# A change to a kernel

A Trainium2 kernel in raw Bass. Each change is traced through the code before it is run; then its result is given, and at the end why.

## The inputs

From the reference program:

~~~python
D_MODEL = 1024
BATCH = 1
SEQ = 512
DEPTH = 1
DEC_BATCH = 8
DEC_SEQ = 1
PAST_LEN = 4096
PAGE_SIZE = 128
HEAD_DIM = 64
N_HEADS_TOTAL = D_MODEL // HEAD_DIM
N_ATT_HEADS = N_HEADS_TOTAL // 2
N_RWKV_HEADS = N_HEADS_TOTAL - N_ATT_HEADS
ATT_WIDTH = N_ATT_HEADS * HEAD_DIM
RWKV_WIDTH = N_RWKV_HEADS * HEAD_DIM
DIL_PATTERNS = ((128, 1), (512, 4), (2048, 16))
MAX_WIN = max(w for w, _ in DIL_PATTERNS)
Q_BLOCK = 128
DECAY_LORA = max(32, int(round(1.8 * D_MODEL ** 0.5 / 32.0)) * 32)
AAA_LORA = max(32, int(round(1.8 * D_MODEL ** 0.5 / 32.0)) * 32)
GATE_LORA = max(32, int(round(0.6 * D_MODEL ** 0.8 / 32.0)) * 32)
D_FF = 256 * int(round(8 * D_MODEL / 3 / 256))
CONV_W = 3
LN_EPS = 1e-5
GN_EPS = 64e-5
ALPHA = (2.0 * DEPTH) ** 0.25
BETA = (8.0 * DEPTH) ** -0.25
RW_SPLITS = (RWKV_WIDTH, 2 * RWKV_WIDTH, 3 * RWKV_WIDTH, 3 * RWKV_WIDTH + DECAY_LORA, 3 * RWKV_WIDTH + DECAY_LORA + AAA_LORA)
IN_COLS = 3 * ATT_WIDTH + RW_COLS
~~~

The reference program's inputs, by name, type and shape:

~~~text
x_prompt: float32 [1, 512, 1024]
x_sample: float32 [8, 1, 1024]
cache_k_win: float32 [1, 8, 2048, 8, 64]
cache_v_win: float32 [1, 8, 2048, 8, 64]
state_shift: float32 [1, 8, 1024]
state_wkv: float32 [1, 8, 8, 64, 64]
state_conv: float32 [1, 8, 2, 2816]
w_in: float32 [1, 1024, 3360]
mu_shift: float32 [1, 1824]
w0: float32 [1, 512]
w_lora_up: float32 [1, 64, 512]
a0: float32 [1, 512]
a_lora_up: float32 [1, 64, 512]
g_lora_up: float32 [1, 160, 512]
k_k: float32 [1, 512]
k_a: float32 [1, 512]
r_k: float32 [1, 8, 64]
gn_w: float32 [1, 512]
gn_b: float32 [1, 512]
w_out: float32 [1, 1024, 1024]
ln1_g: float32 [1, 1024]
ln1_b: float32 [1, 1024]
w_ffn_in: float32 [1, 1024, 5632]
conv_w: float32 [1, 3, 2816]
conv_b: float32 [1, 2816]
w_ffn_out: float32 [1, 2816, 1024]
ln2_g: float32 [1, 1024]
ln2_b: float32 [1, 1024]
~~~

## The kernel

This version passes the check below. Parts that the changes do not touch are left out, as marked.

~~~python
import math
from contextlib import ExitStack
import numpy as np
import concourse.bass as bass
from concourse import mybir
F32 = mybir.dt.float32
F32R = mybir.dt.float32r
ALU = mybir.AluOpType
ACT = mybir.ActivationFunctionType
AX = mybir.AxisListType.X
P = 128
D = 1024
T = 512
B = 8
HD = 64
H = 8
AW = H * HD
KT = D // P
# ... lines 19 to 22 left out
TB = T // P
CC = AW // P
XC = T + 2 * B
XH = XC // 2
TC = T + B
TH = TC // 2
ALPHA = 2.0 ** 0.25
# ... lines 30 to 33 left out
N_ATT = 3 * CC
RW_TILES = [24, 25, 26] + list(range(N_ATT, N_ATT + 3 * CC))
J_RS, J_KS, J_VS = 3, 3 + CC, 3 + 2 * CC
SLOTS = [("r", 0), ("r", J_KS), ("r", J_KS + 1), ("r", J_KS + 2), ("r", J_KS + 3), ("a", 0), ("a", 4), ("a", 8),
# ... lines 38 to 42 left out
IN_ORDER = [i if kind == "a" else RW_TILES[i] for kind, i in SLOTS]
N_IN = len(IN_ORDER)
J_WA, J_G = 0, 1
J_V, J_K, J_KK, J_R = (3 + i * CC for i in range(4))
N_RW = N_IN - N_ATT
# ... lines 48 to 60 left out
NPAR = N_RW + 7 * CC + 4 * KT + 4 * FT + 2 + 4
NSB = 3
NKV = 3
# ... lines 64 to 66 left out
S_TICK = 10
S_SHAPE = [S_TICK + TB * c for c in range(CC)]
S_VTOK = [10, 12, 16, 20]
CH = 64
NCH = T // CH
NLEV = 6
# ... lines 73 to 75 left out
C_KK = C_A0 + CC
C_KA = C_KK + CC
# ... lines 78 to 91 left out
def shape_constants():
# ... lines 93 to 103 left out
    lev = np.zeros((P, NLEV + 1, CH), np.float32)
    for l in range(NLEV):
# ... lines 106 to 108 left out
        lev[:, l] = (row % 2 == 1) & (at == row - 1)
# ... lines 110 to 116 stand in the diff
    c["abias"] = np.where(n > 0, np.log(np.maximum(n, 1)) - slope[:, None, None] * dist, NEG).astype(np.float32)
    far = np.full((NSB, P), -1)
# ... lines 119 to 133 left out
def layer(nc, a):
    perm = ExitStack()
    def sem(name):
        return perm.enter_context(nc.semaphore(name))
# ... lines 138 to 141 left out
    banks = perm.enter_context(nc.psum_tensor("banks", [P, 8, 512], F32))
# ... lines 143 to 146 left out
    par = sb(perm, "par", [P, NPAR])
# ... lines 148 to 151 left out
    mixa_hi = sb(perm, "mixa_hi", [P, CC, TC], F32R)
    mixa_lo = sb(perm, "mixa_lo", [P, CC, TC], F32R)
# ... lines 154 to 170 left out
    level = sb(mixer, "level", [P, NLEV + 1, CH])
    causal = sb(mixer, "causal", [P, 4 * CH])
    rw = sb(mixer, "rw", [P, N_RW + CC, XC])
# ... lines 174 to 176 left out
    aa = sb(mixer, "aa", [P, CC, XC])
# ... lines 178 to 182 left out
    gath = sb(mixer, "gath", [P, CC, 6, B])
    onemka = sb(mixer, "onemka", [P, CC])
    pa = ExitStack()
    x_hi = sb(pa, "x_hi", [P, KT, XC], F32R)
    x_lo = sb(pa, "x_lo", [P, KT, XC], F32R)
# ... lines 188 to 192 left out
    pre = sb(pa, "pre", [P, 2, XC + 4])
# ... lines 194 to 201 left out
    att = sb(pa, "att", [P, N_ATT, XC])
# ... lines 203 to 219 left out
    sprob = sb(pb2, "sprob", [P, NSB, B * H])
# ... lines 221 to 225 left out
    lower = sb(pb2, "lower", [P, H, 2, CH])
    xx = sb(pb2, "xx", [P, H, 2, CH])
    xf = sb(pb2, "xf", [P, H, CH])
    rhs2 = sb(pb2, "rhs2", [P, H, 2 * HD])
    atok = sb(pb2, "atok", [P, AW])
    ktok = sb(pb2, "ktok", [P, AW])
# ... lines 232 to 275 left out
    x_landed = [sem(f"x_landed{k}") for k in range(KT)]
# ... lines 277 to 286 left out
    const_landed = sem("const_landed")
# ... lines 288 to 291 left out
    x_hi_ready = sem("x_hi_ready")
    x_lo_ready = sem("x_lo_ready")
    in_copied = sem("in_copied")
    rw_ready = sem("rw_ready")
    pre_zero = sem("pre_zero")
# ... lines 297 to 306 left out
    a_mix_hi = sem("a_mix_hi")
# ... lines 308 to 320 left out
    s_pback = sem("s_pback")
    s_prob = sem("s_prob")
    s_pv = sem("s_pv")
    s_sum = sem("s_sum")
    s_mix_hi = sem("s_mix_hi")
# ... lines 326 to 329 left out
    lo_act = sem("lo_act")
# ... lines 331 to 342 left out
    ga_done = sem("ga_done")
# ... lines 344 to 351 left out
    y_rows_ps = sem("y_rows_ps")
# ... lines 353 to 355 left out
    bt_ps = sem("bt_ps")
    bt_done = sem("bt_done")
# ... lines 358 to 362 left out
    x0_done = sem("x0_done")
# ... lines 364 to 382 left out
    o_ps = sem("o_ps")
    z_ready = sem("z_ready")
# ... lines 385 to 389 left out
    gn_o = sem("gn_o")
# ... lines 391 to 396 stand in the diff
    n_root = sem("n_root")
# ... lines 398 to 416 left out
    N_CONST = 9
# ... lines 418 to 420 left out
        def own(signal):
            count[signal.name] = count.get(signal.name, 0) + 1
            engine.wait_ge(signal, count[signal.name])
# ... lines 424 to 431 left out
    def unit_of(x, u):
        return x[:, :, u * P:(u + 1) * P] if u < TB else x[:, :, T + 1:XC:2]
    def mixed(x, u):
# ... lines 435 to 440 stand in the diff
        return 2 + p if n == 0 else (2, 6)[p]
    @block.sync
    def _(sp):
        def weights(s):
            n = KT if s < N_IN else k_tiles(s - N_IN)
            if s >= 2:
# ... lines 447 to 449 left out
                else:
                    sp.wait_ge(w_late_ready, s - 1 - N_IN)
# ... lines 452 to 456 left out
        def keys_of(b):
            r = b % NKV
            sp.wait_ge(kv_zero, min(b, NKV - 1) + 1)
            if b >= NKV:
                sp.wait_ge(s_red, b - NKV + 1)
            rows = a["ck"][b].rearrange("r h d -> r (h d)")
            o = r * NSB * AW
            sp.dma_start(kv[:, o:o + AW], rows[PAST - P:PAST, :]).then_inc(kv_landed[r], 16)
            sp.dma_start(kv[0:96, o + AW:o + 2 * AW], rows[PAST - 512:PAST - 128:4, :]).then_inc(kv_landed[r], 16)
            sp.dma_start(kv[0:96, o + 2 * AW:o + 3 * AW], rows[0:PAST - 512:16, :]).then_inc(kv_landed[r], 16)
        def new_key(b):
            r = b % NKV
            o = r * NSB * AW
            sp.dma_start(kv[96:97, o + AW:o + 2 * AW], srow[b:b + 1, AW:2 * AW]).then_inc(kv_landed[r], 16)
        def query(b):
            if b >= 2:
                sp.wait_ge(s_prod, b - 1)
            sp.dma_start(qs[:, b % 2, :], a["q_rows"][b:b + 1, :].broadcast_to([P, AW])).then_inc(q_landed[b % 2], 16)
        def values_of(v):
            g, t = divmod(v, NSB)
            if v == 0:
                sp.wait_ge(s_red, B)
            if v >= 2:
                sp.wait_ge(s_pv, v - 1)
            for j in range(4):
                b = 4 * g + j
                rows = a["cv"][b].rearrange("r h d -> r (h d)")
                o = (v % 2) * 4 * AW + j * AW
                if t == 0:
                    sp.dma_start(kv[:, o:o + AW], rows[PAST - P:PAST, :]).then_inc(vs_landed[v % 2], 16)
                elif t == 1:
                    sp.dma_start(kv[0:96, o:o + AW], rows[PAST - 512:PAST - 128:4, :]).then_inc(vs_landed[v % 2], 16)
                    sp.dma_start(kv[96:97, o:o + AW], srow[b:b + 1, 2 * AW:3 * AW]).then_inc(vs_landed[v % 2], 16)
# ... lines 490 to 495 stand in the diff
            sp.dma_start(t[:], a[n]).then_inc(const_landed, 16)
# ... lines 497 to 528 left out
        query(0)
        new_key(0)
        query(1)
# ... lines 532 to 537 stand in the diff
                if q == 3:
                    continue
                sp.dma_start(svec[64 * v:64 * v + 64, q, :],
                             sixr[q * B:q * B + B, :].rearrange("b (h k) -> b h k", k=HD)).then_inc(sv_landed, 16)
# ... lines 542 to 562 stand in the diff
                         ssa[64 * v:64 * v + 64, 1, :]).then_inc(y_landed, 16)
# ... lines 564 to 572 stand in the diff
        sp.dma_start(a["wkv_out"], st[:, NCH, :]).then_inc(outs, 16)
        for l in range(6, L_FF):
            weights(N_IN + l)
# ... lines 576 to 581 left out
        for half in range(2):
# ... lines 583 to 587 left out
    def _(pool):
        own = settled(pool)
# ... lines 590 to 596 left out
        pool.memset(pre[:, :, 0:1], 0.0).then_inc(pre_zero, 1)
        own(pre_zero)
        pool.wait_ge(slot_used, N_IN)
        for r in range(NKV):
            pool.memset(kv[96:P, r * NSB * AW:(r + 1) * NSB * AW], 0.0).then_inc(kv_zero, 1)
            own(kv_zero)
        def products(b):
            r = b % NKV
            pool.wait_ge(kv_landed[r], 64 * (b // NKV + 1))
            pool.wait_ge(q_landed[b % 2], 16 * (b // 2 + 1))
            rows = kv[:, r * NSB * AW:(r + 1) * NSB * AW].rearrange("p (t n) -> p t n", t=NSB)
# ... lines 608 to 615 stand in the diff
            return x.unsqueeze(2).broadcast_to([P, 32, HD])
# ... lines 617 to 626 stand in the diff
        step(swt[:, :, :], vals(sval[:, :]), keys(2), ALU.mult)
        step(swk, swk, swt[:, :, :], ALU.add)
# ... lines 629 to 668 left out
    def _(ac):
        own = settled(ac)
# ... lines 671 to 676 left out
        def late_high(l):
            n, s = k_tiles(l), N_IN + l
            ac.wait_ge(w_landed[s % 2], 16 * (s // 2 + 1))
            if l < 2:
                ac.wait_ge(sw_y, 1)
            elif l < L_FF:
                ac.wait_ge(o_ps, min(4 * (l - 1), 2 * KT))
            elif l < L_FF + RING:
                ac.wait_ge(o_ps, Z_B + 2 * (l - L_FF + 1))
            elif l < L_DOWN + RING:
                ac.wait_ge(late_used, l - RING - L_FF + 1)
            else:
# ... lines 689 to 701 stand in the diff
                ac.wait_ge(half_used, s + 1)
# ... lines 703 to 705 left out
            if kind == "a":
                if half == 0:
                    ac.wait_ge(x_lo_ready, KT)
# ... lines 709 to 797 left out
        def rows_copy(i):
            ac.wait_ge(s_rows_ps, i + 1)
            ac.activation(srow[0:B, i * AW:(i + 1) * AW], banks[0:B, 7, :], ACT.Copy).then_inc(s_rows, 1)
            own(s_rows)
        def vt_copy(tb):
            ac.wait_ge(vt_ps, tb + 1)
            ac.activation(vt[:, tb, :], banks[:, 6, :], ACT.Copy).then_inc(vt_done, 1)
            own(vt_done)
# ... lines 806 to 813 stand in the diff
            ac.activation(rhs2[:, :, HD:2 * HD], banks[:, 2, :].rearrange("p (h v) -> p h v", h=H), ACT.Copy)\
                .then_inc(b1_done, 1)
            own(b1_done)
        def wu_copy(n):
            for g, b in enumerate((3, 6)):
                ac.wait_ge(wu_ps, 2 * n + g + 1)
                ac.activation(nwu[:, 4 * g:4 * g + 4, :], banks[:, b, :].rearrange("p (h v) -> p h v", h=4),
                              ACT.Copy, scale=-1.0).then_inc(wu_done, 1)
                own(wu_done)
        def ny_copy(n):
            ac.wait_ge(ny_ps, n + 1)
            for j, b in enumerate((6, 2)):
                for c in range(CC):
                    x = slice(c * HD, (c + 1) * HD)
                    ins = ac.activation(nv[:, j, x], banks[:, b, x], ACT.Copy, scale=dec[:, c, 2 * n + j:2 * n + j + 1])
                ins.then_inc(nv_done, 1)
                own(nv_done)
            for j, b in enumerate((6, 2)):
                q = 2 * n + j
                ac.activation(yy[:, :, q * CH:(q + 1) * CH],
                              banks[:, b, 256:512].rearrange("p (c t) -> p c t", c=CC), ACT.Copy)\
                    .then_inc(y0_done, 1)
                own(y0_done)
# ... lines 837 to 844 stand in the diff
                own(bt_done)
        ac.wait_ge(ga_done, 1)
        ac.activation(gath[:, :, 1, :], gath[:, :, 1, :], ACT.Exp, scale=-DEC).then_inc(ga_exp, 1)
        own(ga_exp)
        ac.wait_ge(ends_in, 2 * CC)
        ac.activation(dec[:, :, :], dec[:, :, :], ACT.Exp, scale=DEC).then_inc(ends_done, 1)
# ... lines 851 to 860 stand in the diff
        for tb in range(1, TB):
            vt_copy(tb)
        for c in range(CC):
            ac.wait_ge(bo_done, c + 1)
            ac.activation(rw[:, J_V + c, :], rw[:, J_V + c, :], ACT.Identity, bias=col(C_GB + c)).then_inc(vb_done, 1)
            own(vb_done)
# ... lines 867 to 886 stand in the diff
        def gate_copy(u):
            ac.wait_ge(gate_ps, u + 1)
            if u >= 1:
                ac.wait_ge(gn_g, 2 * u)
            w = CC * (P if u < TB else B)
            ac.activation(gsb[:, 0:w], banks[:, 5, 0:w], ACT.Copy).then_inc(gn_gs, 1)
            own(gn_gs)
# ... lines 894 to 907 left out
        def gn_high(u):
# ... lines 909 to 918 stand in the diff
        own(s_mix_hi)
        ac.wait_ge(y_rows_ps, 1)
# ... lines 921 to 927 stand in the diff
        gn_root(0)
        gn_high(0)
        gate_copy(1)
# ... lines 931 to 970 left out
        for half in range(2):
# ... lines 972 to 1033 left out
    def _(ve):
        own = settled(ve)
        chain = [0]
        def link(ins):
            chain[0] += 1
            ins.then_inc(dve, 1)
            ve.wait_ge(dve, chain[0])
        def tt(out, a0, a1, op):
            return ve.tensor_tensor(out, a0, a1, op)
        def stt(out, a0, s, a1, op0, op1):
            return ve.scalar_tensor_tensor(out, a0, s, a1, op0, op1)
        def w_low(s):
            ve.wait_ge(w_hi_ready, s + 1)
# ... lines 1047 to 1058 stand in the diff
        def shift(s):
            j = SLOTS[s][1]
            r = RW_SEQ.index(j)
            ve.wait_ge(in_copied, 2 * s + 2)
            cur, prev = pre[:, r % 2, 1:1 + XC], pre[:, r % 2, 0:XC]
            out = rw[:, place(j), :]
            link(tt(out, prev, cur, ALU.subtract))
            stt(out, out, col(C_MU + j), cur, ALU.mult, ALU.add).then_inc(rw_ready, 1)
            own(rw_ready)
# ... lines 1068 to 1085 left out
        def mix_lo(c):
            ve.wait_ge(a_mix_hi, c + 1)
            tt(mixa_lo[:, c, 0:T], banks[:, 5, :], mixa_hi[:, c, 0:T].bitcast(F32), ALU.subtract).then_inc(a_mix_lo, 1)
            own(a_mix_lo)
# ... lines 1090 to 1114 left out
        def transform(c):
            link(stt(yy[:, c, :], rw[:, J_R + c, :], col(C_RK + c), rw[:, J_K + c, :], ALU.mult, ALU.mult))
            ve.wait_ge(edec_done, 2 * c + 2)
            for x, e in ((rw[:, J_KK + c, 0:T], edec[:, 0, :, 0:CH]), (rw[:, J_R + c, 0:T], edec[:, 0, :, 1:CH + 1]),
                         (aa[:, c, 0:T], edec[:, 1, :, 1:CH + 1]), (rw[:, J_K + c, 0:T], edec[:, 1, :, 1:CH + 1])):
                x = x.rearrange("p (n t) -> p n t", t=CH)
# ... lines 1121 to 1131 stand in the diff
            if 3 <= s < 3 + CC:
                decay_sums(s - 3)
            if s == 7:
# ... lines 1135 to 1139 left out
                tt(kbig[:, :].rearrange("p (g t) -> p g t", g=4), knorm[:, :].unsqueeze(1).broadcast_to([P, 4, SUM]),
                   par[:, C_QUAD:C_QUAD + 4].unsqueeze(2).broadcast_to([P, 4, SUM]), ALU.mult).then_inc(n_inv, 1)
                own(n_inv)
                ve.wait_ge(lora_out, 2 * CC)
                ve.tensor_copy(gath[:, :, 1, :], yy[:, :, T + 1:XC:2]).then_inc(ga_done, 1)
# ... lines 1145 to 1149 left out
            if 0 <= k < TICKS:
                for p in range(2):
                    soft(2 * k + p)
                for p in range(2):
# ... lines 1154 to 1171 stand in the diff
            ve.wait_ge(pc_ps, 3 * n + 1)
            for p in range(2):
                tt(ms[:, n % 2, p::2, CH:3 * CH], banks[:, post_bank(n, p), :].rearrange("p (c s) -> p c s", c=CC),
                   causal[:, 0:2 * CH].unsqueeze(1).broadcast_to([P, CC, 2 * CH]), ALU.mult).then_inc(sc_done, 1)
                own(sc_done)
        def value_mask(n, p):
            ve.wait_ge(pc_ps, 3 * n + p + 2)
            tt(ms[:, n % 2, p::2, 0:CH], banks[:, value_bank(n, p), 0:256].rearrange("p (c s) -> p c s", c=CC),
               causal[:, CH:2 * CH].unsqueeze(1).broadcast_to([P, CC, CH]), ALU.mult).then_inc(sc_done, 1)
            own(sc_done)
        def halves(n, l):
            for g in range(2):
                k = (NLEV - 1) * 2 * n + 2 * (l - 1) + g
                hs = slice(4 * g, 4 * g + 4)
# ... lines 1186 to 1189 left out
        def update(n, l, g):
            k = (NLEV - 1) * 2 * n + 2 * (l - 1) + g
            hs = slice(4 * g, 4 * g + 4)
# ... lines 1193 to 1236 left out
        def s_score(b):
            r = b % NKV
            ve.wait_ge(s_prod, b + 1)
            ve.tensor_reduce(sscore[:, :, b * H:(b + 1) * H],
                             kv[:, r * NSB * AW:(r + 1) * NSB * AW].rearrange("p (t h d) -> p t h d", t=NSB, d=HD),
                             AX, ALU.add).then_inc(s_red, 1)
            own(s_red)
# ... lines 1244 to 1249 left out
        def s_scaled():
            ve.wait_ge(s_exp, 1)
            link(ve.reciprocal(sstat[:, 2:3], sstat[:, 1:2]))
            ve.tensor_scalar(ssoft, ssoft, sstat[:, 2:3], None, ALU.mult).then_inc(s_prn, 1)
            own(s_prn)
        def own_heads(g):
            ve.wait_ge(own_landed, 16)
            ve.wait_ge(s_pv, NSB * (g + 1))
            tt(sown[:, g, :], banks[:, 7, :], low_up[:, :], ALU.mult).then_inc(s_own, 1)
            own(s_own)
        def state_sum(i):
            if i == 0:
                ve.wait_ge(sw_a, 1)
            else:
                ve.wait_ge(sw_a, 7)
# ... lines 1265 to 1275 stand in the diff
                if n == 0 and l == 1:
                    value_mask(0, 0)
                    value_mask(0, 1)
                if n >= 1 and l == 1:
# ... lines 1280 to 1299 stand in the diff
                for g in range(2):
# ... lines 1301 to 1305 left out
                if l == 3 and n >= 1:
# ... lines 1307 to 1317 stand in the diff
            ve.wait_ge(o_ps, (Z_A, Z_B)[half] + m + 1)
            tt(z[:, m, span(half)], z[:, m, span(half)], banks[:, 2 * (m % 2), 0:TH], ALU.add).then_inc(z_ready, 1)
            own(z_ready)
        def gn_gted(u):
            ve.wait_ge(n_sq, SQ_G + u + 1)
            ve.wait_ge(gn_g, 2 * u + 1)
            tt(unit(gyc, u), unit(banks[:, 4, :], u), unit(gw_gate[:, u % 2, 0, :], u), ALU.mult).then_inc(gn_ya, 1)
# ... lines 1325 to 1332 left out
        def gn_out(u):
# ... lines 1334 to 1336 left out
            tt(unit(gyc, u), unit(gyc, u), unit(gw_gate[:, u % 2, 1, :], u), ALU.add).then_inc(gn_o, 1)
            own(gn_o)
        def gn_low(u):
# ... lines 1340 to 1385 stand in the diff
        gn_gted(4)
# ... lines 1387 to 1544 left out
    def _(pe):
        def mm(out, l, r, start=True, stop=True):
            return pe.matmul(out, l, r, start=start, stop=stop)
        def in_product(s, beside):
            pe.wait_ge(w_lo_ready, s + 1)
            for half in range(2):
                g = 2 * s + half
                if g >= 3:
                    pe.wait_ge(in_copied, g - 2)
# ... lines 1554 to 1561 stand in the diff
                    if i < KT - 1:
                        beside(half, i)
                ins.then_inc(slot_used if half else half_used, 1)
        def v_tokens(c):
# ... lines 1566 to 1568 left out
            else:
                pe.wait_ge(a_pt, 2 * (S_VTOK[c] - S_TICK - 2) + 1)
# ... lines 1571 to 1660 left out
        def vt_rows(tb):
            if tb == 0:
                pe.wait_ge(rw_ready, N_RW)
            else:
                pe.wait_ge(vt_done, tb)
            for c in range(CC):
                ins = pe.transpose(banks[:, 6, c * P:(c + 1) * P], rw[:, J_V + c, tb * P:tb * P + P], ident[:, :])
            ins.then_inc(vt_ps, 1)
# ... lines 1669 to 1691 left out
        def decode_back():
            pe.wait_ge(s_prn, 1)
            for t in range(NSB):
                ins = pe.transpose(banks[:, 7, t * B * H:(t + 1) * B * H], ssoft[:, t * P:(t + 1) * P],
                                   ident[0:B * H, 0:B * H])
            ins.then_inc(s_pback, 1)
        def decode_values(v):
            g, t = divmod(v, NSB)
            landed = (4, 8, 16)[v // 2] if v % 2 == 0 else (8, 12, 16)[v // 2]
            pe.wait_ge(s_prob, 1)
            pe.wait_ge(vs_landed[v % 2], 16 * landed)
            if v == NSB:
                pe.wait_ge(s_own, 1)
            for j in range(4):
                ins = mm(banks[32 * j:32 * j + 32, 7, :], sprob[:, t, 32 * g:32 * g + 32],
                         kv[:, (v % 2) * 4 * AW + j * AW:(v % 2) * 4 * AW + (j + 1) * AW], t == 0, t == NSB - 1)
            ins.then_inc(s_pv, 1)
        def decode_sums():
            pe.wait_ge(s_own, 2)
            for g in range(2):
                for c in range(CC):
                    ins = mm(banks[:, 7, c * B + 4 * g:c * B + 4 * g + 4], sown[:, g, c * P:(c + 1) * P],
                             par[:, C_QUAD:C_QUAD + 4])
            ins.then_inc(s_sum, 1)
        def head(h):
            return 64 * (h % 2), h // 2, slice(h * HD, (h + 1) * HD)
        def rows(j):
            return slice(CH * j, CH * j + CH)
# ... lines 1720 to 1745 left out
        def value_scores(n, p):
# ... lines 1747 to 1752 left out
            for c in range(CC):
                for j in range(2):
                    tok = slice((2 * n + j) * CH, (2 * n + j + 1) * CH)
                    ins = mm(banks[rows(j), value_bank(n, p), c * CH:(c + 1) * CH], aa[rows(p), c, tok],
                             rw[rows(p), J_R + c, tok])
# ... lines 1758 to 1767 stand in the diff
                k = (NLEV - 1) * 2 * n + 2 * (l - 1) + g
                if l == 1:
                    pe.wait_ge(x0_done, 2 * n + g + 1)
# ... lines 1771 to 1864 left out
        def to_tokens(n, i):
            if i >= 1:
                pe.wait_ge(bt_done, 3 * n + i)
            elif n == 0:
# ... lines 1869 to 1875 stand in the diff
        pe.wait_ge(in_copied, 2 * N_IN)
        pe.wait_ge(a_biased, UNITS)
        pe.wait_ge(a_pt, UNITS)
        pe.wait_ge(a_mix_hi, CC)
        pe.wait_ge(a_mix_lo, CC)
        inverse_scores(0, 0)
        inverse_scores(0, 1)
# ... lines 1883 to 1893 stand in the diff
                if n >= 1 and l <= 3:
                    (value_side, solved, step_terms)[l - 1](n - 1)
                if n >= 1 and l == 1:
# ... lines 1897 to 1904 stand in the diff
                    value_terms(n - 1)
                if (n, l) == (0, 1):
# ... lines 1907 to 1918 stand in the diff
                    if l == NLEV - 1 and g == 0 and n >= 1:
                        chain_step(2 * n - 1)
                    if l == NLEV - 1 and g == 1:
                        to_tokens(n, 0)
# ... lines 1923 to 1930 stand in the diff
            if n + 1 < TB:
                start_inverse(n + 1, 0)
# ... lines 1933 to 1939 stand in the diff
        def parts(out, l, c0, count, hi, lo, cols, first, last, beside=None):
            wh, wl = w_at(l)
            for k in range(count):
                c = slice((c0 + k) * P, (c0 + k + 1) * P)
                xh, xl = hi(k)[:, cols], lo(k)[:, cols]
                mm(out, wh[:, c], xh, first and k == 0, False)
                mm(out, wh[:, c], xl, False, False)
                ins = mm(out, wl[:, c], xh, False, last and k == count - 1)
# ... lines 1948 to 1961 stand in the diff
            if half == 0:
                pe.wait_ge(gn_lo, TB - 1)
                pe.wait_ge(z_ready, Z_A + (0 if m < 2 else m - 1))
            else:
                pe.wait_ge(gn_lo, NGN)
                pe.wait_ge(z_ready, Z_A + KT - 1 + m if m < 2 else Z_B + m - 1)
            parts(banks[:, 2 * (m % 2), 0:TH], L_RW + m // 2, CC * (m % 2), CC, lambda k: mixb_hi[:, k, :],
                  lambda k: mixb_lo[:, k, :], span(half), True, True).then_inc(o_ps, 1)
# ... lines 1970 to 1998 left out
        def gn_spread(u):
# ... lines 2000 to 2004 left out
            for c in range(CC):
# ... lines 2006 to 2054 stand in the diff
            for g in range(4):
                ins = mm(banks[32 * g:32 * g + 32, at[0], at[1]:at[1] + Q], ones32[:, :], x[:, g * Q:(g + 1) * Q], first, last)
# ... lines 2057 to 2061 left out
        def ln_sum(half, c):
            pe.wait_ge(z_ready, (Z_A, Z_B)[half] + c + 1)
# ... lines 2064 to 2221 left out
        for half in range(2):
# ... lines 2223 to 2238 left out
def kernel(**inputs):
# ... lines 2240 to 2257 left out
    rows = [mu_tiles] + [w[n].reshape(-1, P) for n in
                         ("w0", "a0", "k_k", "k_a", "r_k", "gn_w", "gn_b", "ln1_g", "ln1_b", "ln2_g", "ln2_b",
                          "conv_w", "conv_b")]
# ... lines 2261 to 2263 left out
    arrays.update(
        x=channel_major(np.concatenate([xp, pairs])),
        xc=channel_major(np.concatenate([xp, xs])),
        x_last=np.concatenate([xp[-1:], xs]),
        w=slots,
        par=np.concatenate(rows).T,
# ... lines 2270 to 2300 left out
~~~

## The check

Each version is built for the chip and then run in the instruction-level simulator with its race detector on. The run must end, and the outputs must be finite and agree with the reference within bounds. A version can fail by a data race, a semaphore race, a deadlock, NaN or inf, wrong values, a read of memory that it has not written, or a refusal by the build. The simulator fills memory that was never written with NaN and refuses most reads of bytes that still belong to an earlier tile. The race detector takes semaphore waits and drains, with what follows from them, as order. Queue order serves between TensorE's matmuls and transposes, except in the row-tile case below; on another engine it does not order a compute instruction's write after an earlier compute instruction's read, whatever the distance. It also counts as data races, when nothing orders them, two engines on one PSUM bank and 32-partition quadrant, reads included; two matmuls from different row tiles of one tiling mode into one bank and quadrant; and two Pool instructions in which different Q7 cores both read or both write the same 16 partitions, the cores being counted from each operand's start partition. A wait on an engine's compute instruction covers its earlier compute instructions. Most reads of SBUF or PSUM bytes last written under another tensor's name are refused, padding included.

## Change 1, to the kernel above

~~~diff
--- before.py
+++ after.py
@@ -110,7 +110,7 @@
     lev[:, NLEV] = k[:, None] == t[None, :]
     c["level"] = lev
     before, upto = k[:, None] < t[None, :], k[:, None] <= t[None, :]
-    c["causal"] = np.concatenate([before, upto, before, lev[:, 0]], 1).astype(np.float32)
+    c["causal"] = np.concatenate([before, upto, before, -lev[:, 0]], 1).astype(np.float32)
     dist = (T - P) + i[:, None] - np.arange(T)[None, :]
     n = (dist >= 0) * ((dist <= 128) * 1 + (dist % 4 == 0) * 1 + (dist % 16 == 0) * 1)
     slope = 2.0 ** -np.arange(1, H + 1)
@@ -391,6 +391,7 @@
     gn_hi = sem("gn_hi")
     gn_lo = sem("gn_lo")
     z_landed = sem("z_landed")
+    zb_landed = sem("zb_landed")
     c_landed = sem("c_landed")
     n_sq = sem("n_sq")
     n_sum = sem("n_sum")
@@ -435,6 +436,8 @@
         return x[:, :, u * P:(u + 1) * P] if u < TB else x[:, :, T:TC]
     def span(half):
         return slice(half * TH, (half + 1) * TH)
+    def attn_part(t):
+        return 2 * (t // 4) + t % 2, t // 2 % 2
     def post_bank(n, p):
         return 2 + p if n == 0 else (3, 6)[p]
     def value_bank(n, p):
@@ -490,6 +493,11 @@
                 else:
                     sp.dma_start(kv[0:96, o:o + AW], rows[0:PAST - 512:16, :]).then_inc(vs_landed[v % 2], 16)
         weights(0)
+        for half in range(2):
+            for q in range(KT // 2):
+                x = slice(half * XH, (half + 1) * XH)
+                sp.dma_start(att[:, 2 * q:2 * q + 2, x], a["x"][:, 2 * q:2 * q + 2, x])\
+                    .then_inc(x_landed[4 * half + q], 16)
         weights(1)
         for n, t in (("par", par), ("ident", ident), ("low_up", low_up), ("ksel", ksel), ("centre", centre),
                      ("ones32", ones32), ("hsel", hsel), ("level", level), ("causal", causal)):
@@ -532,6 +540,7 @@
         for b in range(1, NKV):
             keys_of(b)
             new_key(b)
+        query(2)
         sp.wait_ge(ga_row, 1)
         for v in range(2):
             for q in range(6):
@@ -542,21 +551,19 @@
             sp.dma_start(sval[64 * v:64 * v + 64, :],
                          sixr[3 * B:4 * B, :].rearrange("b (h k) -> b h k", k=HD)[:, :, 32 * v:32 * v + 32])\
                 .then_inc(sv_landed, 16)
-        for b in range(2, B):
+        for b in range(NKV, B):
             query(b)
-            if b + 1 < B:
-                keys_of(b + 1)
-                new_key(b + 1)
+            keys_of(b)
+            new_key(b)
         sp.wait_ge(att_left, 16)
         sp.dma_start(gate_up[:], a["gate_up"]).then_inc(gate_landed, 16)
         sp.dma_start(gsel[:], a["gsel"]).then_inc(sel_landed, 16)
         sp.dma_start(lsel[:], a["lsel"]).then_inc(sel_landed, 16)
-        for v in range(4):
-            values_of(v)
+        values_of(0)
+        values_of(1)
         sp.wait_ge(sw_a, 6)
         for v in range(2):
             sp.dma_start(a["swkv_out"][:, 32 * v:32 * v + 32, :], swk[64 * v:64 * v + 64]).then_inc(state_left, 16)
-        values_of(4)
         sp.wait_ge(sw_y, 1)
         for v in range(2):
             sp.dma_start(yrow[:, :].rearrange("b (h k) -> b h k", k=HD)[:, :, 32 * v:32 * v + 32],
@@ -564,9 +571,12 @@
         sp.wait_ge(state_left, 32)
         weights(N_IN)
         weights(N_IN + 1)
-        values_of(5)
-        sp.wait_ge(bt_ps, 3 * TB)
-        sp.dma_start(z[:, :, :], a["xc"]).then_inc(z_landed, 16)
+        for v in range(2, 6):
+            values_of(v)
+        sp.wait_ge(bt_ps, 3 * TB - 2)
+        sp.dma_start(z[:, 0:CC, :], a["xc"][:, 0:CC, :]).then_inc(z_landed, 16)
+        sp.wait_ge(bt_ps, 3 * TB - 1)
+        sp.dma_start(z[:, CC:KT, :], a["xc"][:, CC:KT, :]).then_inc(zb_landed, 16)
         for l in range(2, 6):
             weights(N_IN + l)
         sp.wait_ge(st_done, NCH)
@@ -608,8 +618,6 @@
             pool.tensor_tensor(rows, rows, qs[:, b % 2, :].unsqueeze(1).broadcast_to([P, NSB, AW]), ALU.mult)\
                 .then_inc(s_prod, 1)
             own(s_prod)
-        for b in range(B):
-            products(b)
         def keys(q):
             return svec[:, q, :].unsqueeze(1).broadcast_to([P, 32, HD])
         def vals(x):
@@ -617,10 +625,14 @@
         def step(out, a0, a1, op):
             pool.tensor_tensor(out, a0, a1, op).then_inc(sw_a, 1)
             own(sw_a)
+        for b in range(NKV):
+            products(b)
         pool.wait_ge(wkv_landed, 32)
         pool.wait_ge(sv_landed, 12 * 16)
         step(swt[:, :, :], swk, keys(4), ALU.mult)
         step(swk, swk, keys(1), ALU.mult)
+        for b in range(NKV, B):
+            products(b)
         pool.wait_ge(sw_sa, 1)
         step(swt[:, :, :], vals(ssa[:, 0, :]), keys(5), ALU.mult)
         step(swk, swk, swt[:, :, :], ALU.subtract)
@@ -689,13 +701,15 @@
                 ac.wait_ge(late_used, 2 * FT + l - RING - L_DOWN + 1)
             ac.activation(w_at(l)[0][:, 0:n * P], w_raw[:, s % 2, 0:n * P], ACT.Copy).then_inc(w_hi_ready, 1)
             own(w_hi_ready)
-        for k in range(KT):
-            ac.dma_start(att[:, k, :], a["x"][:, k, :]).then_inc(x_landed[k], 16)
+        ac.wait_ge(pre_zero, 1)
+        ac.activation(pre[:, 1, 0:1], pre[:, 1, 0:1], ACT.Copy)
         w_high(0)
-        for k in range(KT):
-            ac.wait_ge(x_landed[k], 16)
-            ac.activation(x_hi[:, k, :], att[:, k, :], ACT.Copy).then_inc(x_hi_ready, 1)
-            own(x_hi_ready)
+        for half in range(2):
+            for q in range(KT // 2):
+                x, t = slice(half * XH, (half + 1) * XH), slice(2 * q, 2 * q + 2)
+                ac.wait_ge(x_landed[4 * half + q], 16)
+                ac.activation(x_hi[:, t, x], att[:, t, x], ACT.Copy).then_inc(x_hi_ready, 1)
+                own(x_hi_ready)
         def evac(s, half):
             kind, i = SLOTS[s]
             if half == 0:
@@ -806,8 +820,9 @@
         def x0_copy(n):
             for g in range(2):
                 ac.wait_ge(x0_ps, 2 * n + g + 1)
-                ac.activation(xx[:, 4 * g:4 * g + 4, 0, :],
-                              banks[:, 4 * g, 0:256].rearrange("p (h s) -> p h s", h=4), ACT.Copy).then_inc(x0_done, 1)
+                ac.activation(xx[:, 4 * g:4 * g + 4, :, :].rearrange("p h a s -> p a h s"),
+                              banks[:, 4 * g:4 * g + 2, 0:256].rearrange("p a (h s) -> p a h s", h=4), ACT.Copy)\
+                    .then_inc(x0_done, 1)
                 own(x0_done)
         def b1_copy(n):
             ac.wait_ge(b1_ps, n + 1)
@@ -837,8 +852,8 @@
         def token_copy(n):
             for i in range(3):
                 ac.wait_ge(bt_ps, 3 * n + i + 1)
-                if i < 2:
-                    ac.activation((atok if i == 0 else ktok)[:, :], banks[:, 6, :], ACT.Copy).then_inc(bt_done, 1)
+                if i != 1:
+                    ac.activation((atok if i else ktok)[:, :], banks[:, 6, :], ACT.Copy).then_inc(bt_done, 1)
                 else:
                     ac.activation(rhs2[:, :, 0:HD], banks[:, 6, :].rearrange("p (h k) -> p h k", h=H), ACT.Copy)\
                         .then_inc(bt_done, 1)
@@ -851,10 +866,11 @@
         own(ends_done)
         ac.wait_ge(slot_used, N_IN)
         ac.wait_ge(a_mix_lo, CC)
-        for i in range(3):
-            rows_copy(i)
+        rows_copy(0)
+        x0_copy(0)
+        rows_copy(1)
         vt_copy(0)
-        x0_copy(0)
+        rows_copy(2)
         ac.wait_ge(ga_ps, 1)
         ac.activation(sixr[:, :], banks[0:6 * B, 7, :], ACT.Copy).then_inc(ga_row, 1)
         own(ga_row)
@@ -867,20 +883,24 @@
         ac.wait_ge(att_left, 16)
         for n in range(TB):
             if n >= 1:
+                if n == TB - 1:
+                    ac.wait_ge(s_pback, 1)
+                    ac.activation(sprob[:, :, :], banks[:, 7, 0:NSB * B * H].rearrange("p (t n) -> p t n", t=NSB),
+                                  ACT.Copy).then_inc(s_prob, 1)
+                    own(s_prob)
                 b1_copy(n - 1)
                 wu_copy(n - 1)
+                if n == TB - 1:
+                    ac.activation(rw[:, J_G:J_G + 2, :], rw[:, J_G:J_G + 2, :], ACT.Sigmoid).then_inc(lo_act, 1)
+                    own(lo_act)
                 if n == 2:
                     ac.wait_ge(s_max, 1)
                     ac.activation(ssoft, ssoft, ACT.Exp, bias=sstat[:, 0:1], accum_out=sstat[:, 1:2]).then_inc(s_exp, 1)
                     own(s_exp)
-                    ac.wait_ge(s_pback, 1)
-                    ac.activation(sprob[:, :, :], banks[:, 7, 0:NSB * B * H].rearrange("p (t n) -> p t n", t=NSB),
-                                  ACT.Copy).then_inc(s_prob, 1)
-                    own(s_prob)
+                ny_copy(n - 1)
                 if n == TB - 1:
-                    ac.activation(rw[:, J_G:J_G + 2, :], rw[:, J_G:J_G + 2, :], ACT.Sigmoid).then_inc(lo_act, 1)
-                    own(lo_act)
-                ny_copy(n - 1)
+                    late_high(0)
+                    late_high(1)
             token_copy(n)
             if n + 1 < TB:
                 x0_copy(n + 1)
@@ -909,10 +929,9 @@
             ac.wait_ge(gn_o, u + 1)
             ac.activation(mixed(mixb_hi, u), unit(gyc, u), ACT.Copy).then_inc(gn_hi, 1)
             own(gn_hi)
-        late_high(0)
-        late_high(1)
         b1_copy(TB - 1)
         wu_copy(TB - 1)
+        gate_copy(0)
         ac.wait_ge(s_sum, 1)
         ac.activation(mixa_hi[:, :, T:TC], banks[:, 7, 0:CC * B].rearrange("p (c b) -> p c b", c=CC), ACT.Copy)\
             .then_inc(s_mix_hi, 1)
@@ -921,7 +940,6 @@
         ac.activation(yy[:, :, T + 1:XC:2], banks[:, 7, CC * B:2 * CC * B].rearrange("p (c b) -> p c b", c=CC), ACT.Copy)\
             .then_inc(y_dec, 1)
         own(y_dec)
-        gate_copy(0)
         gn_square(0)
         ny_copy(TB - 1)
         late_high(2)
@@ -1047,12 +1065,12 @@
             tt(w_lo[:, s % 2, :], w_raw[:, s % 2, :], w_hi[:, s % 2, :].bitcast(F32), ALU.subtract).then_inc(w_lo_ready, 1)
             own(w_lo_ready)
         w_low(0)
-        for k in range(KT):
-            ve.wait_ge(x_hi_ready, k + 1)
-            tt(x_lo[:, k, :], att[:, k, :], x_hi[:, k, :].bitcast(F32), ALU.subtract).then_inc(x_lo_ready, 1)
-            own(x_lo_ready)
-        ve.wait_ge(const_landed, 16 * N_CONST)
-        link(ve.tensor_scalar(onemka[:, :], par[:, C_KA:C_KA + CC], -1.0, 1.0, ALU.mult, ALU.add))
+        for half in range(2):
+            for q in range(KT // 2):
+                x, t = slice(half * XH, (half + 1) * XH), slice(2 * q, 2 * q + 2)
+                ve.wait_ge(x_hi_ready, 4 * half + q + 1)
+                tt(x_lo[:, t, x], att[:, t, x], x_hi[:, t, x].bitcast(F32), ALU.subtract).then_inc(x_lo_ready, 1)
+                own(x_lo_ready)
         link(ve.memset(ones, 1.0))
         link(ve.memset(kbig[:, 0:NCH * (CH + 1):CH + 1], 0.0))
         link(ve.memset(cum[:, :, :, 0:1], 0.0))
@@ -1121,11 +1139,14 @@
                 tt(x, x, e, ALU.mult).then_inc(qb_done, 1)
                 own(qb_done)
         for s in range(N_IN + 1):
-            if s >= 1 and SLOTS[s - 1][0] == "r":
+            if s == 1:
+                ve.wait_ge(const_landed, 16 * N_CONST)
+                link(ve.tensor_scalar(onemka[:, :], par[:, C_KA:C_KA + CC], -1.0, 1.0, ALU.mult, ALU.add))
+            if 1 <= s < N_IN and SLOTS[s - 1][0] == "r":
                 shift(s - 1)
             if s + 1 < N_IN:
                 w_low(s + 1)
-            if s >= S_TICK + TB + 1 and (s - S_TICK - 1) % TB == 0:
+            if S_TICK + TB + 1 <= s < N_IN and (s - S_TICK - 1) % TB == 0:
                 mix_lo((s - S_TICK - 1) // TB - 1)
             if 2 <= s < 2 + CC:
                 key_in(s - 2)
@@ -1154,18 +1175,13 @@
                     scale(2 * k + p)
             if s in S_SHAPE:
                 transform(S_SHAPE.index(s))
-        for q, src in ((0, rw[:, J_R:J_R + CC]), (2, rw[:, J_K:J_K + CC]), (3, rw[:, J_V:J_V + CC]),
-                       (4, rw[:, J_KK:J_KK + CC]), (5, aa)):
-            ve.tensor_copy(gath[:, :, q, :], src[:, :, T + 1:XC:2]).then_inc(ga_done, 1)
-            own(ga_done)
         eye = level[:, NLEV, :]
         def inverse_start(n, g):
             ve.wait_ge(sc_ps, 2 * n + g + 1)
             hs = slice(4 * g, 4 * g + 4)
-            link(tt(lower[:, hs, :, :].rearrange("p (c b) a s -> p b c (a s)", b=2),
-                    banks[:, 4 * g:4 * g + 2, 0:256].rearrange("p b (c s) -> p b c s", c=2),
-                    causal[:, 2 * CH:4 * CH].unsqueeze(1).unsqueeze(1).broadcast_to([P, 2, 2, 2 * CH]), ALU.mult))
-            tt(xx[:, hs, 1, :], eye.unsqueeze(1).broadcast_to([P, 4, CH]), lower[:, hs, 1, :], ALU.subtract)\
+            tt(lower[:, hs, :, :].rearrange("p (c b) a s -> p b c (a s)", b=2),
+               banks[:, 4 * g:4 * g + 2, 0:256].rearrange("p b (c s) -> p b c s", c=2),
+               causal[:, 2 * CH:4 * CH].unsqueeze(1).unsqueeze(1).broadcast_to([P, 2, 2, 2 * CH]), ALU.mult)\
                 .then_inc(xt_done, 1)
             own(xt_done)
         def key_masks(n):
@@ -1265,11 +1281,16 @@
             ve.tensor_reduce(ssa[:, i, :], swt[:, :, :], AX, ALU.add).then_inc(sw_y if i else sw_sa, 1)
             own(sw_y if i else sw_sa)
         ve.wait_ge(slot_used, N_IN)
-        ve.wait_ge(a_mix_hi, CC)
+        mix_lo(CC - 1)
         ve.wait_ge(ends_done, 1)
         inverse_start(0, 0)
         inverse_start(0, 1)
+        shift(N_IN - 1)
         key_masks(0)
+        for q, src in ((0, rw[:, J_R:J_R + CC]), (2, rw[:, J_K:J_K + CC]), (3, rw[:, J_V:J_V + CC]),
+                       (4, rw[:, J_KK:J_KK + CC]), (5, aa)):
+            ve.tensor_copy(gath[:, :, q, :], src[:, :, T + 1:XC:2]).then_inc(ga_done, 1)
+            own(ga_done)
         for n in range(TB):
             for l in range(1, NLEV):
                 halves(n, l)
@@ -1280,20 +1301,19 @@
                     key_masks(n)
                 if n >= 1 and l in (2, 3):
                     value_mask(n, l - 2)
-                if n == 0 and l >= 4:
-                    s_score(l - 4)
+                if (n, l) == (0, 5):
+                    s_score(0)
                 if n == 1:
-                    s_score(l + 1)
+                    s_score(l)
                 if (n, l) == (2, 1):
-                    s_score(B - 1)
-                if (n, l) == (2, 2):
+                    state_sum(0)
+                if n == 2 and l in (2, 3):
+                    s_score(l + 4)
+                if (n, l) == (2, 4):
                     s_shifted()
-                    state_sum(0)
-                if (n, l) == (2, 3):
-                    s_scaled()
-                if (n, l) == (3, 2):
+                if (n, l) == (3, 1):
                     state_sum(1)
-                if (n, l) == (3, 3):
+                if (n, l) == (3, 4):
                     own_heads(0)
                 if l == 5 and n >= 1:
                     chain_state(2 * n - 1)
@@ -1307,11 +1327,14 @@
                     transitions(n - 1)
                 if l == 4 and n >= 1:
                     chain_state(2 * n - 2)
+                if (n, l) == (2, 4):
+                    s_scaled()
             if n >= 1:
                 add_y(n - 1)
-        def attn_sum(m, half):
-            ve.wait_ge(o_ps, 2 * m + half + 1)
-            stt(z[:, m, span(half)], z[:, m, span(half)], ALPHA, banks[:, half, 0:TH], ALU.mult, ALU.add)\
+        def attn_sum(t):
+            m, half = attn_part(t)
+            ve.wait_ge(o_ps, t + 1)
+            stt(z[:, m, span(half)], z[:, m, span(half)], ALPHA, banks[:, t % 2, 0:TH], ALU.mult, ALU.add)\
                 .then_inc(z_ready, 1)
             own(z_ready)
         def rwkv_sum(half, m):
@@ -1340,46 +1363,47 @@
             ve.wait_ge(gn_hi, u + 1)
             tt(mixed(mixb_lo, u), unit(gyc, u), mixed(mixb_hi, u).bitcast(F32), ALU.subtract).then_inc(gn_lo, 1)
             own(gn_lo)
+        ve.wait_ge(z_landed, 16)
+        attn_sum(0)
         own_heads(1)
-        ve.wait_ge(z_landed, 16)
-        attn_sum(0, 0)
+        attn_sum(1)
         ve.wait_ge(s_mix_hi, 1)
         tt(mixa_lo[:, :, T:TC], banks[:, 7, 0:CC * B].rearrange("p (c b) -> p c b", c=CC),
            mixa_hi[:, :, T:TC].bitcast(F32), ALU.subtract).then_inc(s_mix_lo, 1)
         own(s_mix_lo)
-        attn_sum(0, 1)
         transitions(TB - 1)
-        attn_sum(1, 0)
-        attn_sum(1, 1)
+        attn_sum(2)
+        attn_sum(3)
         gn_gted(0)
-        attn_sum(2, 0)
+        attn_sum(4)
         chain_state(NCH - 2)
         gn_recip(0)
-        attn_sum(2, 1)
+        attn_sum(5)
         chain_state(NCH - 1)
         add_y(TB - 1)
         gn_out(0)
         gn_low(0)
-        attn_sum(3, 0)
-        attn_sum(3, 1)
+        attn_sum(6)
+        attn_sum(7)
         gn_gted(1)
-        attn_sum(4, 0)
+        ve.wait_ge(zb_landed, 16)
+        attn_sum(8)
         gn_recip(1)
-        attn_sum(4, 1)
+        attn_sum(9)
         gn_out(1)
         gn_low(1)
-        attn_sum(5, 0)
+        attn_sum(10)
         gn_gted(2)
-        attn_sum(5, 1)
+        attn_sum(11)
         gn_recip(2)
-        attn_sum(6, 0)
+        attn_sum(12)
         gn_out(2)
         gn_low(2)
-        attn_sum(6, 1)
+        attn_sum(13)
         gn_gted(3)
-        attn_sum(7, 0)
+        attn_sum(14)
         gn_recip(3)
-        attn_sum(7, 1)
+        attn_sum(15)
         gn_out(3)
         gn_low(3)
         rwkv_sum(0, 0)
@@ -1554,8 +1578,8 @@
                 out, cols = banks[:, g % 3, 0:XH], slice(half * XH, (half + 1) * XH)
                 for i in range(KT):
                     wh, wl = (w[:, s % 2, i * P:(i + 1) * P] for w in (w_hi, w_lo))
-                    if g == 0:
-                        pe.wait_ge(x_lo_ready, i + 1)
+                    if g < 2 and i % 2 == 0:
+                        pe.wait_ge(x_lo_ready, 4 * g + i // 2 + 1)
                     mm(out, wh, x_hi[:, i, cols], i == 0, False)
                     mm(out, wh, x_lo[:, i, cols], False, False)
                     ins = mm(out, wl, x_hi[:, i, cols], False, i == KT - 1)
@@ -1758,10 +1782,17 @@
             ins.then_inc(pc_ps, 1)
         def start_inverse(n, g):
             pe.wait_ge(xt_done, 2 * n + g + 1)
-            for i in range(4):
-                for j in range(2):
-                    ins = mm(banks[rows(1 - j), 4 * g, i * CH:(i + 1) * CH], xx[rows(j), 4 * g + i, 1, :],
-                             level[rows(j), NLEV, :])
+            o = slice(0, 4 * CH)
+            for j in range(2):
+                eye = level[rows(j), NLEV, :]
+                for a in range(2):
+                    mm(banks[rows(j ^ 1 ^ a), 4 * g + a, o], eye, eye.unsqueeze(1).broadcast_to([CH, 4, CH]), True, False)
+            for j in range(2):
+                eye = level[rows(j), NLEV, :]
+                mm(banks[rows(j), 4 * g + 1, o], eye, lower[rows(j), 4 * g:4 * g + 4, 1, :], False, True)
+                for i in range(4):
+                    ins = mm(banks[rows(1 - j), 4 * g, i * CH:(i + 1) * CH], lower[rows(j), 4 * g + i, 1, :], eye,
+                             False, i == 3)
             ins.then_inc(x0_ps, 1)
         def half_products(n, l):
             for g in range(2):
@@ -1869,7 +1900,7 @@
                 pe.wait_ge(vt_done, TB)
             else:
                 pe.wait_ge(y0_done, 2 * n - 1)
-            x = (aa[:, 0:CC, :], rw[:, J_K:J_K + CC, :], rw[:, J_KK:J_KK + CC, :])[i]
+            x = (rw[:, J_K:J_K + CC, :], rw[:, J_KK:J_KK + CC, :], aa[:, 0:CC, :])[i]
             for c in range(CC):
                 ins = pe.transpose(banks[:, 6, c * P:(c + 1) * P], x[:, c, n * P:n * P + P], ident[:, :])
             ins.then_inc(bt_ps, 1)
@@ -1883,11 +1914,10 @@
         key_scores(0)
         token_rows(0)
         start_inverse(0, 0)
+        start_inverse(0, 1)
         token_rows(1)
-        start_inverse(0, 1)
         vt_rows(0)
         token_rows(2)
-        vt_rows(1)
         for n in range(TB):
             for l in range(1, NLEV):
                 half_products(n, l)
@@ -1897,8 +1927,6 @@
                     key_scores(n)
                 if n >= 1 and l in (2, 3):
                     value_scores(n, l - 2)
-                if (n, l) == (2, 4):
-                    decode_back()
                 if n >= 1 and l == 4:
                     if n >= 2:
                         chain_step(2 * n - 2)
@@ -1907,12 +1935,14 @@
                     value_scores(0, 0)
                     value_scores(0, 1)
                     gathered()
-                if (n, l) in ((0, 2), (0, 3)):
-                    vt_rows(l)
-                if (n, l) == (2, 5):
-                    decode_values(0)
-                if n == 3 and l != 3:
-                    decode_values((1, 2, 0, 3, 4)[l - 1])
+                    vt_rows(1)
+                if (n, l) == (0, 2):
+                    vt_rows(2)
+                    vt_rows(3)
+                if n == 3 and l <= 3:
+                    decode_values(l - 1)
+                if (n, l) == (3, 5):
+                    decode_values(3)
                 for g in range(2):
                     if l == NLEV - 1 and n + 1 < TB:
                         inverse_scores(n + 1, g)
@@ -1923,8 +1953,10 @@
                     full_products(n, l, g)
                 if n == 0 and l >= 2:
                     bonus(l - 2)
-                if (n, l) == (2, 1):
+                if (n, l) == (2, 3):
                     decode_scores()
+                if (n, l) == (2, 5):
+                    decode_back()
             to_tokens(n, 1)
             if n >= 1:
                 state_outputs(n - 1)
@@ -1933,7 +1965,6 @@
             to_tokens(n, 2)
             if n + 1 < TB:
                 start_inverse(n + 1, 1)
-        decode_values(NKV + 2)
         pe.wait_ge(d_done, 2 * (NLEV - 1) * TB)
         pe.wait_ge(st_done, NCH - 2)
         pe.wait_ge(yi_done, TB - 1)
@@ -1948,14 +1979,14 @@
                 if beside and k < count - 1:
                     beside(k)
             return ins
-        def attn_out(m, half):
-            n = 2 * m + half
+        def attn_out(t):
+            m, half = attn_part(t)
             pe.wait_ge(w_late_ready, m // 2 + 1)
-            if n >= 2:
-                pe.wait_ge(z_ready, n - 1)
-            if n == 1:
+            if t >= 2:
+                pe.wait_ge(z_ready, t - 1)
+            if t == 2:
                 pe.wait_ge(s_mix_lo, 1)
-            parts(banks[:, half, 0:TH], m // 2, CC * (m % 2), CC, lambda k: mixa_hi[:, k, :], lambda k: mixa_lo[:, k, :],
+            parts(banks[:, t % 2, 0:TH], m // 2, CC * (m % 2), CC, lambda k: mixa_hi[:, k, :], lambda k: mixa_lo[:, k, :],
                   span(half), True, True).then_inc(o_ps, 1)
         def rwkv_out(half, m):
             pe.wait_ge(w_late_ready, L_RW + m // 2 + 1)
@@ -2006,49 +2037,51 @@
                 ins = mm(banks[:, 4, c * w:(c + 1) * w], gsel[:, c, :], grs[:, 0:w])
             ins.then_inc(n_spread, 1)
         value_side(TB - 1)
-        decode_sums()
-        attn_out(0, 0)
+        decode_values(4)
+        attn_out(0)
         solved(TB - 1)
-        attn_out(0, 1)
+        decode_values(5)
+        attn_out(1)
         gate(0)
         step_terms(TB - 1)
+        decode_sums()
         pe.wait_ge(y_landed, 32)
         for c in range(CC):
             ins = pe.transpose(banks[:, 7, CC * B + c * B:CC * B + (c + 1) * B], yrow[:, c * P:(c + 1) * P],
                                ident[0:B, 0:B])
         ins.then_inc(y_rows_ps, 1)
-        attn_out(1, 0)
-        attn_out(1, 1)
+        attn_out(2)
+        attn_out(3)
         gn_centre(0)
         value_terms(TB - 1)
-        attn_out(2, 0)
+        attn_out(4)
         chain_step(NCH - 2)
         gn_var(0)
-        attn_out(2, 1)
+        attn_out(5)
         chain_step(NCH - 1)
         state_outputs(TB - 1)
         gn_spread(0)
-        attn_out(3, 0)
+        attn_out(6)
         gate(1)
-        attn_out(3, 1)
+        attn_out(7)
         gn_centre(1)
-        attn_out(4, 0)
+        attn_out(8)
         gn_var(1)
-        attn_out(4, 1)
+        attn_out(9)
         gn_spread(1)
         gate(2)
-        attn_out(5, 0)
+        attn_out(10)
         gn_centre(2)
-        attn_out(5, 1)
+        attn_out(11)
         gn_var(2)
-        attn_out(6, 0)
+        attn_out(12)
         gn_spread(2)
         gate(3)
-        attn_out(6, 1)
+        attn_out(13)
         gn_centre(3)
-        attn_out(7, 0)
+        attn_out(14)
         gn_var(3)
-        attn_out(7, 1)
+        attn_out(15)
         gn_spread(3)
         gate(4)
         def chunk_sums(at, x, first, last):
~~~

### Trace

1. Hunks in order.
- `causal`: last block negated. New semaphore `zb_landed`; new `attn_part`.
- sync: x loads into `att` moved here as 8 pieces on `x_landed`; `query(2)` earlier; key loop from `NKV`; `values_of(2..5)` later; `z` loaded in two parts.
- Pool: products 0–2, two steps, then products 3–7.
- ACT: touch of `pre`; `x_hi` by halves; `x0_copy` reads banks 4g and 4g+1; `token_copy` order; `sprob`, sigmoid, `late_high`, `gate_copy(0)` moved.
- VE: `x_lo` by halves; `onemka`, `mix_lo(CC-1)`, `shift(N_IN-1)`, `gath` copies moved; `inverse_start` no longer writes `xx`; score/softmax places; `attn_sum(t)`.
- PE: `x_lo_ready` waits; `start_inverse` accumulates identities; `to_tokens` order; decode pieces moved; tail reordered (banks 0, 1, 7).

2. x pieces. ACT and VE run half 0 q=0..3, then half 1. For g=0, i=0,2,4,6 PE waits `x_lo_ready` 1,2,3,4; for g=1 it waits 5,6,7,8. Those match pieces `4*half+q`. The evac of an attention slot waits `x_lo_ready, KT` = 8, still the full count, so `att` is not overwritten early. `pre[:, 1, 0:1]` is copied onto itself after `pre_zero` ≥ 1; VE's `shift` waits `in_copied`, later ACT work. Closed.

3. `start_inverse`. Does any bank and quadrant get two row tiles? j=0, a=0 goes from rows 0–63 to rows 64–127 of bank 4g; j=0, a=1 to rows 0–63 of bank 4g+1; j=1 is the mirror. The later matmuls write `rows(j)` of 4g+1 and `rows(1 - j)` of 4g from the same `rows(j)`. One row tile per bank-quadrant throughout. Each is opened once by `True, False`, and the Trainium skill's PSUM page says `first_mm` clears the bits of the bank on the written quadrants only, so the two halves do not disturb each other. Values: `lower[..,1,:]` is now −L, so bank 4g+1 holds I−L and bank 4g its transpose, as `xx` slots 1 and 0 held before. `x0_copy` places a=0 in slot 0 and a=1 in slot 1. Further readers of `lower` slot 1 would be in left-out lines.

4. `mix_lo(CC-1)`: N_IN is 15+12=27, and s=27 gave (27−11)/4−1=3; the bound removes it and the explicit call restores it. PE's `a_mix_lo, CC` wait precedes `inverse_scores`, and VE issues `mix_lo` before `inverse_start`. No cycle. `shift(26)` assumes an "r" last slot; the end of SLOTS is left out. `vt_rows(0)` waits `rw_ready, N_RW`, and `gath` copies now follow the shift.

5. Token order. `to_tokens`: i=0 `J_K`, 1 `J_KK`, 2 `aa`; `token_copy`: i=0 `ktok`, 1 `rhs2`, 2 `atok`. They match. Does `ktok` get overwritten early? ACT waits `bt_ps` 3n+1, issued at l=5, g=1, after `chain_step(2*n-1)` at g=0. The exact `bt_done` waits of the consumers are left out.

6. Decode up to n=3. `s_score`: (0,5) gives 0, n=1 gives 1–5, (2,2) gives 6 and (2,3) gives 7: all eight. sync's `query(2)` waits `s_prod` 1, met by `products(0)`; `keys_of(3)` waits `s_red` 1 from (0,5); `keys_of(7)` waits 5, met at (1,4). Pool's 192 on `sv_landed` comes from DMAs issued after `ga_row`, before those `s_red` waits. `state_sum(0)` needs `sw_a` 1; step 3 rewrites `swt` only after `sw_sa`. At (2,4), `s_shifted` follows PE's `decode_scores` at (2,3); ACT's `s_exp` then frees `s_scaled`, and `decode_back` at (2,5) waits `s_prn`. Whether `transitions(1)` at its earlier place waits for `ny_copy(1)`, which ACT now issues after an `s_max` given at (2,4), is in left-out lines.

7. Values. v=0,1,2 at (3,1),(3,2),(3,3), v=3 at (3,5), after `own_heads(0)` at (3,4), which waits `s_pv` 3. sync's `values_of(5)` waits `s_pv` 4, met at (3,5). v=4 and 5 run in the tail and `own_heads(1)` waits `s_pv` 6; VE reaches it after `attn_sum(0)`, whose matmuls precede `solved`. No cycle found.

8. `z`. t=0..7 gives m=0,1,0,1,2,3,2,3 and halves 0,0,1,1,0,0,1,1; t=8 starts m=4. VE waits `zb_landed` before `attn_sum(8)`, so the second part is covered. Banks t%2 are reused after `z_ready` t−1. `s_mix_lo` is needed first by half 1, columns 260–519, and t=2 is the first such. As an operand wait it suffices. `z`'s placement is left out.

9. But what else did that `s_mix_lo` wait order? The old tail was `decode_sums`, `attn_out(0,0)`, `solved`, `attn_out(0,1)` with `n == 1` waiting `s_mix_lo`, then the transposes of `yrow` into bank 7. So PE had seen both readers of bank 7 finish. The new order is `decode_values(5)`, `attn_out(1)`, `gate(0)`, `step_terms`, `decode_sums()`, `pe.wait_ge(y_landed, 32)`, transposes, and only afterwards `attn_out(2)` with the wait.

10. Accesses: `decode_sums` writes bank 7 columns 0–31 and gives `s_sum`. ACT waits `s_sum` 1 and reads `banks[:, 7, 0:CC * B]` into `mixa_hi`; VE waits `s_mix_hi` and reads the same columns. PE's transposes write `banks[:, 7, CC * B + c * B:...]`, columns 32–63, on all 128 partitions. Can `y_landed` stand in for the lost wait? It comes from sync's two DMAs after `sw_y`, fed by VE's `state_sum(1)` at (3,1), long before; nothing there depends on `s_mix_hi` or `s_mix_lo`. `decode_sums` is printed whole and waits only `s_own` 2. No wait stands between it and the transposes that covers ACT's or VE's reads. Disjoint columns do not help: the PSUM page says a TensorE write against a ScalarE or VectorE read in one bank and quadrant collides even so.

11. A second pair follows: ACT's `yy` read of bank 7 waits `y_rows_ps`, which no longer implies `s_mix_lo`, so it is unordered with VE's `mixa_lo` read of bank 7.

12. Weighing. The build rules seem kept by the new operands (three free dimensions, fp32, one PSUM input each), and no deadlock closes on printed lines. Possible trouble in left-out lines (`transitions`, the SLOTS tail, `bt_done` waits) stays open and is weaker. The bank 7 conflict is present on every schedule, since the ordering wait now stands after the write it ordered. The forecast is a data race reported between PE's `yrow` transposes and the ACT or VE reads of bank 7.

Verdict before the run: it fails with a data race (chance of passing: 5 in 100).

### Result

The version failed with a data race.

~~~text
PsumBankConflict: PSUM bank conflict (core 0): Activation READ(banks) and the earlier PE WRITE(banks) both use PSUM bank 7, partitions 0-31, and nothing orders them: the earlier instruction is PE instruction #3498 and engine Activation is only synchronized with PE instructions through #3494.
Prior Instruction I-8706 :  PE Matmult out=[dt.float32@banks_set+3640:[[4096, 128], [1, 8]]] in=[dt.float32@ident_set:[[128, 8], [1, 8]], dt.float32@yrow_set+384:[[512, 8], [1, 128]]] start_tensor_calc=True stop_tensor_calc=True is_transpose=True tile_size=(32, 128) tile_position=(0, 0)  update:S[y_rows_ps]++1
Current Instruction I-1744 : ACT Activation wait:S[s_sum]>=1 out=[dt.float32r@mixa_hi_set+512:[[2080, 128], [520, 4], [1, 8]]] in=[dt.float32@banks_set+3584:[[4096, 128], [1, 32]], 0, 1, 0] func=ActivationFunctionType.Copy  update:S[s_mix_hi]++1
~~~

## Trying a fix

Steps 9 to 11 found this. PE #3498 is the last `yrow` transpose (3640 = bank 7, column 56); I-1744 is the `mixa_hi` read, synchronized only through #3494, the last `decode_sums` matmul. PE must wait for `s_mix_lo` before the transposes, which orders both readers.

~~~diff
--- before.py
+++ after.py
@@ -2046,4 +2046,5 @@
         step_terms(TB - 1)
         decode_sums()
+        pe.wait_ge(s_mix_lo, 1)
         pe.wait_ge(y_landed, 32)
         for c in range(CC):
~~~

VE gives `s_mix_lo` after its bank 7 read and after `s_mix_hi`, so the wait covers both reads, and `y_rows_ps` then orders the `yy` copy too. No cycle shows: VE needs `o_ps` 2, `s_pv` 6 and ACT's `s_mix_hi`, ACT needs `gate_ps` 1 and `s_sum`, all but `s_mix_hi` issued by PE before the wait. No count changes. A second fault in the reordered tail or in left-out lines is the remaining risk, so passing is likely. Chance of passing: 85 in 100.

The patched version passed the check.

The run confirms that the `s_mix_lo` wait removes the race; the patched version was not run on a chip. It cures the fault, since both readers finish before PE writes bank 7 again, and adds no order beyond that need. It gives up the overlap of the transposes with those reads and leaves the wait at `t == 2` redundant. Issuing the transposes after `attn_out(3)` would also order them.

## Why change 1 failed

The deciding rule is in the check and in the Trainium skill's PSUM page: two engines must not use one bank and quadrant at once, and disjoint columns do not help. Before the change, the `n == 1` wait in `attn_out(0, 1)` protected the transposes. By that page a chip overlapping these accesses raises `PSUM_COLLISION` and readers mostly get wrong data; harm there is not run.

The trace in hindsight. Steps 9 and 10 decided it and hold: the `s_mix_lo` wait stood after the transposes, and `y_landed` does not replace it. The message confirms the ACT side; VE's read of bank 7 into `mixa_lo` was exposed in the same way on the printed lines but is not named.

Step 11's second pair, ACT's `yy` read against VE's read, is closed in the patched version: there `y_rows_ps` follows the `s_mix_lo` wait.

Steps 3 to 6 and 8 left doubts on left-out lines (`lower` readers, the SLOTS tail, `bt_done` waits, `transitions`, `z`'s placement). The patched version keeps them all, so the check finds no fault there.

To carry over. When matmul work is reordered and a semaphore wait moves with it, list every later PSUM write that the wait also protected, by bank and quadrant rather than by column, and find what orders each one after the readers now.
